# A change to a kernel

A Trainium2 kernel in Tile for eight cores. Each change is traced through the code before it is run; then its result is given, and at the end why.

## The inputs

From the reference program:

~~~python
D_MODEL = 2048
BATCH = 1
SEQ = 512
DEPTH = 1
MEM_LEN = 256
ROPE_THETA = 500000.0
EPS = 1e-6
Q_BLOCK = 128
NEG = -1e30
NSA_HEADS = 16
NSA_KV_HEADS = 4
NSA_HPG = NSA_HEADS // NSA_KV_HEADS
NSA_DK = 96
NSA_DV = 64
NSA_ROT = NSA_DK // 4
CMP_BLOCK = 32
CMP_STRIDE = 16
SEL_BLOCK = 64
SEL_TOPK = 16
WINDOW = 512
MLA_HEADS = 16
MLA_NOPE = 64
MLA_ROPE = 32
MLA_DV = 64
MLA_Q_RANK = 512
MLA_KV_RANK = 256
XA_HEADS = 4
XA_DIM = 128
D_FF = 4 * D_MODEL
SPLITS = (NSA_HEADS * NSA_DK,
          NSA_KV_HEADS * NSA_DK, NSA_KV_HEADS * NSA_DV,
          NSA_KV_HEADS * NSA_DK, NSA_KV_HEADS * NSA_DV,
          NSA_KV_HEADS * NSA_DK, NSA_KV_HEADS * NSA_DV,
          NSA_HEADS * 3,
          MLA_Q_RANK, MLA_KV_RANK, MLA_ROPE,
          D_MODEL, D_MODEL)
D_IN = (NSA_HEADS * NSA_DK + 3 * NSA_KV_HEADS * (NSA_DK + NSA_DV) + NSA_HEADS * 3
        + MLA_Q_RANK + MLA_KV_RANK + MLA_ROPE + 2 * D_MODEL)
kernel_name = 'hybrid_nsa_mla_gated_block'
~~~

The reference program's inputs, by name, type and shape, before any split over the cores:

~~~text
x: bfloat16 [1, 512, 2048]
mem: bfloat16 [1, 256, 2048]
g_mix: bfloat16 [1, 2048]
w_in: bfloat16 [1, 2048, 8400]
cmp_pos_k: bfloat16 [1, 32, 96]
cmp_w1_k: bfloat16 [1, 3072, 96]
cmp_w2_k: bfloat16 [1, 96, 96]
cmp_pos_v: bfloat16 [1, 32, 64]
cmp_w1_v: bfloat16 [1, 2048, 64]
cmp_w2_v: bfloat16 [1, 64, 64]
mla_g_q: bfloat16 [1, 512]
mla_w_uq: bfloat16 [1, 512, 1536]
mla_g_kv: bfloat16 [1, 256]
mla_w_uk: bfloat16 [1, 256, 1024]
mla_w_uv: bfloat16 [1, 256, 1024]
w_o_nsa: bfloat16 [1, 1024, 2048]
w_o_mla: bfloat16 [1, 1024, 2048]
w_out: bfloat16 [1, 2048, 2048]
g_xattn: bfloat16 [1, 2048]
g_mem: bfloat16 [1, 2048]
xa_wq: bfloat16 [1, 2048, 512]
xa_wkv: bfloat16 [1, 2048, 1024]
xa_wo: bfloat16 [1, 512, 2048]
g_mlp: bfloat16 [1, 2048]
w_ff1: bfloat16 [1, 2048, 8192]
w_ff2: bfloat16 [1, 8192, 2048]
g_final: bfloat16 [2048]
~~~

## The kernel

This version passes the check below. Parts that the changes do not touch are left out, as marked.

~~~python
import numpy as np
import ml_dtypes
import concourse.bass as bass
from concourse import mybir
BF = mybir.dt.bfloat16
HF = mybir.dt.float16
F32 = mybir.dt.float32
AF = mybir.ActivationFunctionType
ALU = mybir.AluOpType
AX = mybir.AxisListType
C8 = ("core_a", "core_b", "hbm")
EPS = 1e-6
NEG = -1e30
D = 2048
def input_shard_spec():
    return {
        "w_o_nsa": (None, None, C8),
        "w_o_mla": (None, None, C8),
        "w_out": (None, None, C8),
        "xa_wq": (None, C8, None),
        "xa_wo": (None, None, C8),
        "mla_w_uq": (None, None, C8),
# ... lines 23 to 36 left out
    for tt in range(4):
# ... lines 38 to 47 left out
    def rope(dim):
        inv = (1.0 / (np.float32(500000.0) ** (np.arange(0, dim, 2, dtype=np.float32) / np.float32(dim)))).astype(np.float32)
        ang = np.arange(512, dtype=np.float32)[:, None] * inv[None, :]
        c, s = np.cos(ang), np.sin(ang)
        cc = np.concatenate([c, c], 1).reshape(4, 128, dim).transpose(1, 0, 2)
        ss = np.concatenate([-s, s], 1).reshape(4, 128, dim).transpose(1, 0, 2)
        return cc.reshape(128, -1), ss.reshape(128, -1)
# ... lines 55 to 60 left out
class _Driver:
    def __init__(self, slots):
        self.eng = dict(PE=0.0, ACT=0.0, DVE=0.0, POOL=0.0, SP=0.0)
        self.dma = 2.0
        self.ev = {}
        self.free = {k: [0.0] * n for k, n in slots.items()}
        self.gens = []
        self.n = 0
        self.base = 0.0
        self.end = 0.0
        self.rels = []
        self.sets = []
    def op(self, e, cost):
        t = max(self.eng[e], self.base)
        self.eng[e] = t + cost
        self.end = max(self.end, t + cost)
    def rel(self, r):
        self.rels.append(r)
    def set(self, e):
        self.sets.append((e, None))
    def transfer(self, e, us, lat):
        self.dma = max(self.dma, self.end + 0.5) + us
        self.sets.append((e, self.dma + lat))
    def spawn(self, name, prio, g):
        self.n += 1
        it = dict(name=name, prio=prio, g=g, t=self.end, n=self.n, held=0)
        try:
            it["need"] = next(g)
        except StopIteration:
            return
        self.gens.append(it)
    def lighter(self):
        return "DVE" if self.eng["DVE"] < self.eng["ACT"] else "ACT"
# ... lines 94 to 129 left out
def _n(ap):
    n = 1
    for d in ap.shape[1:]:
        n *= d
    return n
class _Eng:
    def __init__(self, k, eng, name):
        self.k, self.eng, self.name = k, eng, name
# ... lines 138 to 156 left out
def kernel(tc, ins, outs):
    nc = tc.nc
    V, S, T, SY = nc.vector, nc.scalar, nc.tensor, nc.sync
# ... lines 160 to 167 left out
    with st:
        P_ = st.enter_context(tc.sbuf_pool(name="persist", bufs=1))
        W1 = st.enter_context(tc.sbuf_pool(name="work1", bufs=1))
        W2 = st.enter_context(tc.sbuf_pool(name="work2", bufs=2))
        SM = st.enter_context(tc.sbuf_pool(name="small", bufs=4))
# ... lines 173 to 178 left out
        SC = 96.0 ** -0.5
        def acc():
            return psA.tile([128, 512], F32, tag="acc", name="acc")
        def accS():
            return psS.tile([128, 512], F32, tag="s", name="s")
        def fil():
            return psF.tile([128, 512], F32, tag="f", name="f")
        def as16(t, dt=HF):
            return t[:].bitcast(dt)
        def tps(dt=HF):
            return psT.tile([128, 1024], dt, tag="tp", name="tp")
        def sub(t, off, shape, dt=HF, p=128):
            n = 1
            for d in shape:
                n *= d
            e = 2 if dt == F32 else 1
            v = t[0:p, off // 2:off // 2 + n * e]
            if dt != HF:
                v = v.bitcast(dt)
            if len(shape) > 1:
                names = [f"a{i}" for i in range(len(shape))]
                v = v.rearrange("p (" + " ".join(names) + ") -> p " + " ".join(names), **dict(zip(names, shape)))
            return v
        o_all = [P_.tile([128, 8, 2, 256], HF, name=f"oall{h}") for h in range(2)]
        mx_all = [P_.tile([128, 8, 2, 256], HF, name=f"mxall{h}") for h in range(2)]
        h2_all = [P_.tile([128, 8, 516], BF, name=f"h2all{h}") for h in range(2)]
        rs_rcv = [P_.tile([128, 2, 256], BF, name=f"rsrcv{h}") for h in range(2)]
        of = [t[:].rearrange("p a b c -> p (a b c)") for t in o_all]
# ... lines 207 to 216 left out
        KB = 1024
        R0 = P_.tile([128, 8192], HF, name="R0")
        R1 = P_.tile([128, 16384], HF, name="R1")
        R2 = P_.tile([128, 8192], HF, name="R2")
        R3 = P_.tile([128, 8608], HF, name="R3")
        hT = P_.tile([128, 2, 512], F32, name="hT")
# ... lines 223 to 226 left out
        w_om = sub(R0, 4 * KB, [8, 256], BF)
        w_out = sub(R0, 8 * KB, [16, 256], BF)
        xh = sub(R1, 0, [16, 512])
        wg = sub(R1, 16 * KB, [16, 512], BF)
        memt = [sub(R1, 16 * KB, [2048]), hT[:].rearrange("p a b -> p (a b)").bitcast(HF)]
        memT = sub(R1, 20 * KB, [16, 128])
        wkv = sub(R1, 24 * KB, [16, 256], BF)
        wf1 = sub(R1, 0, [16, 1024], BF)
        a1a = sub(R3, 0, [16, 346], BF)
        a1q = sub(R3, 11072, [16, 192], BF)
# ... lines 237 to 239 left out
        w_xo = sub(R3, 12 * KB, [4, 256], BF)
        xT = sub(R3, 14 * KB, [2, 512], BF)
        o = [0]
        def r2(shape, dt=HF, p=128):
            n = (4 if dt == F32 else 2)
            for d in shape:
                n *= d
            off = o[0]
            o[0] += (n + 31) // 32 * 32
            return sub(R2, off, shape, dt, p)
        cT = [r2([6, 256]) for e in range(2)]
        krf = r2([2, 1, 32], F32)
# ... lines 252 to 255 left out
        qmn = r2([2, 2, 2, 96])
        wf2a = sub(R2, 0, [4, 2048], BF)
        cb = P_.tile([128, bft.shape[1]], BF, name="cb")
        cf = P_.tile([128, ft.shape[1]], F32, name="cf")
# ... lines 260 to 271 left out
        identh = P_.tile([128, 128], HF, name="identh")
        sg = P_.tile([128, 4, 512], HF, name="sg")
        sgt = sg[:].rearrange("p a b -> p (a b)")
        kvs = [sub(sgt, h * 960, [2, 240]) for h in range(2)]
        cgs = [sub(sgt, 1920 + h * 848, [2, 106], F32) for h in range(2)]
        qk = P_.tile([128, 4096], HF, name="qk")
# ... lines 278 to 281 left out
        mxs_ = [P_.tile([128, 516], HF, name=f"mxs{h}") for h in range(2)]
        mxs = [t[:, 0:512].rearrange("p (a b) -> p a b", a=2) for t in mxs_]
        h2s = [t[:].bitcast(BF) for t in mxs_]
        oT = [P_.tile([128, 2, 256], HF, name=f"oT{h}") for h in range(2)]
        rss = P_.tile([128, 2, 256], BF, name="rss")
        kx = P_.tile([128, 256], HF, name="kx")
        vx = P_.tile([128, 2, 128], HF, name="vx")
        gF = P_.tile([128, 256], F32, name="gF")
        gfin = P_.tile([8, 256], BF, name="gfin")
        r2s = P_.tile([128, 4], F32, name="r2s")
        gT = P_.tile([128, 48], F32, name="gT")
        rp = P_.tile([128, 4], F32, name="rp")
        E1s = ExitStack()
        E1 = E1s.enter_context(tc.sbuf_pool(name="early", bufs=1))
        E2 = E1s.enter_context(tc.sbuf_pool(name="early2", bufs=2))
        x = ins["x"][0]
        win = ins["w_in"][0]
        def wcols(off, n):
            return win[:, bass.ds(off, n)].rearrange("(k p) c -> p k c", p=128)
        all_recv = [t[:] for t in o_all + mx_all + h2_all + rs_rcv]
        cc = st.enter_context(tc.collective(replica_groups=[list(range(8))], shared_outs=all_recv, sems=30))
        sems = list(cc.sems)
        def rows(ap):
            return ap.rearrange("(k p) -> k p", p=128)
        g42 = E1.tile([48, 128], BF, name="g42")
        gB = E1.tile([128, 768], BF, name="gB")
        w_uq = E1.tile([128, 4, 192], BF, name="w_uq")
        w_uk = E1.tile([128, 2, 128], BF, name="w_uk")
        w_uv = E1.tile([128, 2, 128], BF, name="w_uv")
        w2k = E1.tile([96, 96], BF, name="w2k")
        w2v = E1.tile([64, 64], BF, name="w2v")
        pk = E1.tile([32, 96], BF, name="pk")
        pv = E1.tile([32, 64], BF, name="pv")
        xo = E1.tile([128, 4, 256], BF, name="xo")
        onesf = E1.tile([128, 128], F32, name="onesf")
        rb = E1.tile([128, 512], F32, name="rb")
        qT = E1.tile([96, 2, 512], HF, name="qT")
        kT = E1.tile([96, 2, 512], HF, name="kT")
        vv = E1.tile([128, 4, 3, 64], HF, name="vv")
        vm = E1.tile([128, 4, 128], HF, name="vm")
        kp = E1.tile([96, 2, 512], HF, name="kp")
        vp = E1.tile([64, 2, 512], HF, name="vp")
        gsg = E1.tile([128, 4, 2, 3], F32, name="gsg")
        posT = E1.tile([96, 64], F32, name="posT")
        kccT = E1.tile([96, 31], HF, name="kccT")
        vcc = [E1.tile([16, 64], HF, name=f"vcc{h}") for h in range(2)]
        K = _Driver(dict(A=2, S=2, T=2, O=1, F=1, P=2, PT=2, FS=2, FO=2, U=1, H=1, Q=2, G=2, XR=2))
        TT, VV, SS = T, V, S
        T, V, S = _Eng(K, TT, "PE"), _Eng(K, VV, "DVE"), _Eng(K, SS, "ACT")
        def st_(eng, ev=(), acq=()):
            return (eng, (ev,) if isinstance(ev, str) else tuple(ev), tuple(acq))
        def ld(out, in_, ev=None, us=0.5):
            K.op("SP", 0.06)
            K.dma = max(K.dma, K.end) + us
            if ev:
                K.sets.append((ev, K.dma + 2.0))
            return SY.dma_start(out=out, in_=in_)
        def send(ev, us, dst, src, acq, **kw):
            s = sems.pop(0)
            K.op("POOL", 0.5)
            cc.remote_dma_broadcast_einops(dst, src, remote_sem=s, **kw)
            cc.wait_inc(s, 16, acquire=[acq])
            K.transfer(ev, us, 1.5)
        def kxc(ap, p=128):
            return ap.rearrange("(k p) c -> p k c", p=p)
        def loads0():
            yield st_("SP")
            ld(xt[0], x[0:128, :], "x0", 1.6)
            ld(cb[:], bfd[:], "cb", 0.6)
            ld(g42[0:16, :], rows(ins["g_mix"][0]), "g", 0.05)
            ld(xt[1], x[128:256, :], "x1", 1.6)
            ld(a1a[:, :, 0:240], wcols(pid * 240 + 1536, 240), None, 5.5)
            ld(xt[2], x[256:384, :], "x2", 1.6)
            ld(a1a[:, :, 240:346], wcols(pid * 106 + 3456, 106), "a1", 2.5)
            ld(xt[3], x[384:512, :], "x3", 1.6)
            ld(g42[16:32, :], rows(ins["g_mem"][0]), None, 0.05)
            ld(g42[32:34, :], rows(ins["g_xattn"][0]), None, 0.05)
            ld(g42[34:36, :], rows(ins["g_mlp"][0]), None, 0.05)
            ld(pk[:], ins["cmp_pos_k"][0], None, 0.05)
            ld(pv[:], ins["cmp_pos_v"][0], "misc", 0.05)
            ld(a1q, wcols(pid * 192, 192), "a1q", 4.4)
            ld(cf[:], fd[:], None, 0.9)
            ld(gB[:, 0:512], ins["mla_g_q"][:, :].to_broadcast([128, 512]), None, 0.4)
            ld(gB[:, 512:768], ins["mla_g_kv"][:, :].to_broadcast([128, 256]), "cf", 0.3)
            ld(w_uq[:], kxc(ins["mla_w_uq"][0]), None, 1.1)
            ld(w_uk[:], kxc(ins["mla_w_uk"][0]), None, 0.4)
            ld(w_uv[:], kxc(ins["mla_w_uv"][0]), "wu", 0.4)
            wkvd = ins["xa_wkv"][0]
            ld(memt[0].bitcast(BF), ins["mem"][0, 0:128, :], "mem0", 1.6)
            ld(wkv[:, :, 0:128], kxc(wkvd[:, bass.ds(grp * 128, 128)]), None, 2.9)
            ld(wkv[:, :, 128:256], kxc(wkvd[:, bass.ds(grp * 128 + 512, 128)]), "wkv", 2.9)
            yield st_("SP", ("xh00", "xh01", "xh02", "xh03"))
            ld(memt[1].bitcast(BF), ins["mem"][0, 128:256, :], "mem1", 1.6)
            ld(w2k[:], ins["cmp_w2_k"][0], None, 0.1)
            ld(w2v[:], ins["cmp_w2_v"][0], "w2", 0.1)
            ld(xo[:], x[:, bass.ds(pid * 256, 256)].rearrange("(t p) c -> p t c", p=128), "xo", 0.8)
            ld(gfin[:], ins["g_final"].rearrange("(c f) -> c f", c=8), "gfin", 0.05)
            yield st_("SP", ("a10", "a11", "a12", "a13"))
            ld(w1k, ins["cmp_w1_k"][0].rearrange("(j d) c -> d j c", d=96), None, 2.5)
            ld(w1v, ins["cmp_w1_v"][0].rearrange("(j d) c -> d j c", d=64), "w1", 1.8)
            yield st_("SP", ("q0", "q1", "q2", "q3"))
            ld(w_on, kxc(ins["w_o_nsa"][0]), None, 1.6)
            ld(w_om, kxc(ins["w_o_mla"][0]), "wo", 1.6)
            ld(w_out, kxc(ins["w_out"][0]), "wout", 3.2)
            ld(w_xq, kxc(ins["xa_wq"][0]), None, 0.8)
            ld(w_xo, kxc(ins["xa_wo"][0]), "wx", 0.8)
        def loads1():
            yield st_("SP", ("memkv",))
            ld(wg[:, :, 0:256], wcols(pid * 256 + 4304, 256), None, 3.2)
            ld(wg[:, :, 256:512], wcols(pid * 256 + 6352, 256), "wg", 3.2)
        def loads2():
            yield st_("SP", ("gates",))
            for i in range(8):
                ld(wf1[:, i * 2:(i + 1) * 2, :], kxc(ins["w_ff1"][0][i * 256:(i + 1) * 256, :]), f"wf1{i}", 1.6)
                yield st_("SP", (f"wf1{i}",))
        def loads3():
            yield st_("SP", ("mk1", "mq2", "mq3"))
            w2d = ins["w_ff2"][0]
            for i in range(4):
                ld(wf2a[:, i:i + 1, :], kxc(w2d[i * 128:(i + 1) * 128, :]), f"wf2{i}", 1.6)
                yield st_("SP", (f"wf2{i}",))
            yield st_("SP", ("late",))
            for i in range(4):
                ld(late["wf2b"][:, i:i + 1, :], kxc(w2d[512 + i * 128:640 + i * 128, :]), f"wf2{i + 4}", 1.6)
                yield st_("SP", (f"wf2{i + 4}",))
        late = {}
        I32 = mybir.dt.int32
        def consts():
            yield st_("DVE", "cb")
            V.tensor_copy(identh[:], ident)
            V.memset(onesf[:], 1.0)
            K.set("identh")
            yield st_("PE", "g", "F")
            tp = as16(fil(), BF)
            T.transpose(tp[:, 0:16], g42[0:16, :], ident[0:16, 0:16])
            yield st_("DVE")
            V.tensor_copy(gT[:, 0:16], tp[:, 0:16])
            K.rel("F")
            K.set("gT")
            yield st_("PE", "misc", "F")
            tp = as16(fil(), BF)
            T.transpose(tp[0:96, 0:32], pk[:], ident[0:32, 0:32])
            T.transpose(tp[0:64, 32:64], pv[:], ident[0:32, 0:32])
            T.transpose(tp[:, 64:100], g42[0:36, :], ident[0:36, 0:36])
            yield st_("DVE")
            V.tensor_copy(posT[:, 0:32], tp[0:96, 0:32])
            V.tensor_copy(posT[0:64, 32:64], tp[0:64, 32:64])
            V.tensor_copy(gT[:, 16:36], tp[:, 80:100])
            K.rel("F")
            K.set("posT")
        def rope(x3, c3, s3, half, shape):
            ta = E2.tile(shape, F32, tag="ropea", name="ropea")
            tb = E2.tile(shape, F32, tag="ropeb", name="ropeb")
            V.tensor_tensor(ta[:], x3, c3, ALU.mult)
            V.tensor_tensor(tb[:, :, :, 0:half], x3[:, :, :, half:2 * half], s3[:, :, :, 0:half], ALU.mult)
            V.tensor_tensor(tb[:, :, :, half:2 * half], x3[:, :, :, 0:half], s3[:, :, :, half:2 * half], ALU.mult)
            V.tensor_tensor(x3, ta[:], tb[:], ALU.add)
        def rsqrt(v, n):
            y = SM.tile([128, n], F32, tag=f"rsy{n}", name="rsy")
            a = SM.tile([128, n], F32, tag=f"rsa{n}", name="rsa")
# ... lines 442 to 452 left out
        def x_rows(h):
            ss = SM.tile([128, 2], F32, tag="ss2", name="ss")
# ... lines 455 to 457 left out
            v = SM.tile([128, 2], F32, tag="v2", name="v")
            yy = SM.tile([128, 2], F32, tag="yy2", name="yy")
            a = SM.tile([128, 2], F32, tag="aa2", name="aa")
            p2 = SM.tile([128, 2], F32, tag="p2", name="p2")
            ip = SM.tile([128, 2], F32, tag="ip2", name="ip2")
# ... lines 463 to 486 left out
            yield st_("DVE")
            V.tensor_tensor(rp[:, 2 * h:2 * h + 2], yy[:], ip[:], ALU.mult)
            K.set(f"rp{2 * h}")
            K.set(f"rp{2 * h + 1}")
        def x_stage(h, b):
            hs = slice(h * 256, (h + 1) * 256)
            yield st_("PE", (f"xs{2 * h}", "gT"), "T")
            tp = tps(BF)
# ... lines 495 to 501 left out
            for k in range(4):
                kk_ = b * 4 + k
                S.activation(xh[:, kk_, hs], tp[:, k * 256:(k + 1) * 256], AF.Identity, scale=gT[:, kk_:kk_ + 1])
            K.set(f"xh{h}{b}")
            yield st_("DVE")
            for k in range(4):
                kk_ = b * 4 + k
                V.scalar_tensor_tensor(xl[:, kk_, hs], tp[:, k * 256:(k + 1) * 256], gT[:, kk_:kk_ + 1], xh[:, kk_, hs], ALU.mult, ALU.subtract)
            K.rel("T")
            K.set(f"xl{h}{b}")
        def a1_stage(h, t):
            tt = 2 * h + t
            ps = None
            for e, xx in enumerate((xh, xl)):
                for b in range(4):
                    yield st_("PE", ("a1", f"x{'hl'[e]}{h}{b}"), "S" if ps is None else "")
                    if ps is None:
                        ps = accS()
                    for k in range(b * 4, b * 4 + 4):
                        T.matmul(ps[:, 0:346], xx[:, k, tt * 128:(tt + 1) * 128], a1a[:, k, :], start=(k + e == 0), stop=(k + e == 16))
            yield st_("ACT", f"rp{tt}")
            S.activation(cgs[h][:, t, :], ps[:, 240:346], AF.Identity, scale=rp[:, tt:tt + 1])
            S.activation(kvs[h][:, t, :], ps[:, 0:240], AF.Identity, scale=rp[:, tt:tt + 1])
            K.rel("S")
            K.set(f"a1{tt}")
        def a1_send(h):
            yield st_("POOL", (f"a1{2 * h}", f"a1{2 * h + 1}"))
            send(f"cg{h}", 2.6, cg_all[h], cgs[h], cg_all[h], repeat="R p t c -> S p t R c")
            yield st_("POOL")
            send(f"kv{h}", 2.8, kv_all[h], kvs[h], kv_all[h], repeat="R p t c -> S p t R c")
        def q_stage(h, t):
# ... lines 533 to 543 left out
            qn = E2.tile([128, 1, 2, 96], F32, tag="qn", name="qn")
# ... lines 545 to 549 left out
            qn16 = W2.tile([128, 2, 96], HF, tag="sqb", name="qn16")
# ... lines 551 to 557 left out
            (V.tensor_copy if K.lighter() == "DVE" else S.copy)(qT[:, :, tt * 128:(tt + 1) * 128], tp[0:96, 0:256].rearrange("p (h c) -> p h c", h=2))
# ... lines 559 to 561 left out
        def mla_head(h):
            cv = cg_all[h].rearrange("p t r c -> p t (r c)")
            yield st_("ACT", (f"cg{h}",) + (("mk0", "mq0", "mq1") if h else ()), ("U",))
            ssq = SM.tile([128, 2, 2], F32, tag="ssq", name="ssq")
            rq = P_.tile([128, 2, 2], F32, name=f"rq{h}")
# ... lines 567 to 580 left out
        def mla_kr(h):
            cv = cg_all[h].rearrange("p t r c -> p t (r c)")
            yield st_("DVE", (f"cg{h}", "cf") + (("c0", "c1") if h else ()))
            V.memset(krn[:, :, :, 0:64], 0.0)
            V.tensor_copy(krf[:, :, 0, :], cv[:, :, 816:848])
            rope(krf[:], cbt[:, 2 * h:2 * h + 2, :].unsqueeze(2), sbt[:, 2 * h:2 * h + 2, :].unsqueeze(2), 16, [128, 2, 1, 32])
            V.tensor_copy(krn[:, 0, :, 64:96], krf[:, :, 0, :])
            V.tensor_tensor(krn[:, 1, :, 64:96], krf[:, :, 0, :], krn[:, 0, :, 64:96], ALU.subtract)
            K.set(f"krn{h}")
# ... lines 590 to 656 left out
            (V.tensor_copy if K.lighter() == "DVE" else S.copy)(qmTa[:, :, :, tt * 128:(tt + 1) * 128], tp[0:96, 0:512].rearrange("p (e h c) -> p e h c", e=2, h=2))
            K.rel("A")
            K.set(f"mq{tt}")
        def nsa_prep(h):
            kvv = kv_all[h].rearrange("p t r c -> p t (r c)")
            yield st_("DVE", (f"kv{h}", "cf"))
            kk = E2.tile([128, 2, 3, 96], HF, tag="kk", name="kk")
# ... lines 664 to 689 left out
        def compress(h, which):
# ... lines 691 to 700 left out
            xs = E2.tile([96, 16], F32, tag="gx", name="gx")
            uu = E2.tile([96, 16], F32, tag="gu", name="gu")
            g = E2.tile([96, 16], HF, tag="gg", name="gg")
# ... lines 704 to 729 left out
        def unit(tt, hh, kind):
            nk = tt + 1
            h = tt // 2
            qs_ = slice(tt * 128, (tt + 1) * 128)
            if kind == 2:
                terms = [(qmT[0][:, hh, qs_], kmT[0][:, hh, :]), (qmT[1][:, hh, qs_], kmT[0][:, hh, :]), (qmT[0][:, hh, qs_], kmT[1][:, hh, :])]
# ... lines 736 to 745 left out
            nm = SM.tile([128, 1], F32, tag="nm", name="nm")
            V.tensor_reduce(nm[:], s[:, 0:nk * 128], AX.X, ALU.max, negate=True)
            yield st_("ACT", (), "P")
            p = E2.tile([128, 512], HF, tag="p", name="p")
# ... lines 750 to 754 left out
            for k in range(nk):
                T.transpose(tp[:, k * 128:(k + 1) * 128], p[:, k * 128:(k + 1) * 128], identh[:])
            K.rel("P")
            yield st_("ANY", (), ("PT",))
            pt = E2.tile([128, 512], HF, tag="pt", name="pt")
            (V.tensor_copy if K.lighter() == "DVE" else S.copy)(pt[:, 0:nk * 128], tp[:, 0:nk * 128])
# ... lines 761 to 763 left out
            for k in range(nk):
                v = vm[:, k, hh * 64:(hh + 1) * 64] if kind == 2 else vv[:, k, kind + 1, :]
                T.matmul(o, pt[:, k * 128:(k + 1) * 128], v, start=(k == 0), stop=(k == nk - 1))
            K.rel("PT")
            left[tt] -= 1
            if left[tt] == 0:
                K.set(f"units{tt}")
        def cmp_unit(tt, hh):
# ... lines 772 to 778 left out
            nm = SM.tile([128, 1], F32, tag="nm", name="nm")
            V.tensor_reduce(nm[:], s[:, 0:nb], AX.X, ALU.max, negate=True)
            yield st_("ACT", (), "P")
            p = E2.tile([128, 512], HF, tag="p", name="p")
# ... lines 783 to 785 left out
            tp = tps()
            T.transpose(tp[0:15, 0:128], p[:, 0:15], identh[:])
            if tt >= 2:
                T.transpose(tp[0:16, 128:256], p[:, 15:31], identh[:])
            K.rel("P")
            yield st_("DVE", (), ("PT",))
            pt = E2.tile([128, 512], HF, tag="pt", name="pt")
            V.tensor_copy(pt[0:15, 0:128], tp[0:15, 0:128])
# ... lines 794 to 798 left out
            if tt >= 2:
                T.matmul(ops_[tt][:, 0, hh, :], pt[0:16, 128:256], vcc[1][:], start=False, stop=True)
            K.rel("PT")
            left[tt] -= 1
            if left[tt] == 0:
                K.set(f"units{tt}")
        def attention(tt, prio):
            h, t = tt // 2, tt % 2
            yield st_("DVE", (f"mk{h}",) + ((f"started{tt - 1}",) if tt else ()), "O")
            sums[tt] = P_.tile([128, 4, 2], F32, name=f"sums{tt}")
            ops_[tt] = psO.tile([128, 4, 2, 64], F32, tag="o", name="o")
            left[tt] = 8
            K.set(f"O{tt}")
            K.set(f"started{tt}")
            for kind in (2, 0, 1):
                for hh in range(2):
                    K.spawn(f"att{tt}", prio, unit(tt, hh, kind))
            for hh in range(2):
                K.spawn(f"att{tt}", prio, cmp_unit(tt, hh))
            yield st_("DVE", (f"units{tt}", f"gsg{h}"))
            rs = SM.tile([128, 4, 2], F32, tag="rsum", name="rsum")
            V.reciprocal(rs[:], sums[tt][:])
            for hh in range(2):
                g = gsg[:, tt, hh, :]
                gt = SM.tile([128, 3], F32, tag="gt", name="gt")
                V.tensor_scalar(gt[:], g, 0.5, 0.5, ALU.mult, ALU.add)
                V.tensor_tensor(rs[:, 0:3, hh], rs[:, 0:3, hh], gt[:], ALU.mult)
            if tt == 0:
                V.tensor_scalar(rs[:, 0, :], rs[:, 0, :], valid, None, ALU.mult)
            tmp = W1.tile([128, 4, 128], F32, tag="otmp", name="otmp")
            V.tensor_tensor(tmp[:].rearrange("p k (h c) -> p k h c", h=2), ops_[tt][:], rs[:].unsqueeze(3).to_broadcast([128, 4, 2, 64]), ALU.mult)
            K.rel("O")
            yield st_("DVE")
            on = E2.tile([128, 2, 128], HF, tag="on", name="on")
            V.tensor_tensor(tmp[:, 0, :], tmp[:, 0, :], tmp[:, 1, :], ALU.add)
            V.tensor_tensor(on[:, 0, :], tmp[:, 0, :], tmp[:, 2, :], ALU.add)
            V.tensor_copy(on[:, 1, :], tmp[:, 3, :])
            yield st_("PE", (), "T")
            tp = tps()
            for i in range(2):
                T.transpose(tp[:, i * 128:(i + 1) * 128], on[:, i, :], identh[:])
            yield st_("ACT")
            S.copy(oT[h][:, :, t * 128:(t + 1) * 128], tp[:, 0:256].rearrange("p (i c) -> p i c", i=2))
            K.rel("T")
            K.set(f"att{tt}")
            if t:
                yield st_("POOL", (f"att{tt - 1}",))
                send(f"o{h}", 2.9, o_all[h][:], oT[h][:], o_all[h][:], repeat="R p i c -> S p R i c")
        def gates():
            for tt in range(4):
                yield st_("DVE", (f"rp{tt}", "identh", "a12", "a13"))
                dg = W1.tile([128, 128], F32, tag="gz", name="diag")
                V.tensor_scalar(dg[:], ident, rp[:, tt:tt + 1], None, ALU.mult)
                yield st_("PE", (), "F")
                ps = fil()
                T.matmul(ps[:, 0:128], onesf[:], dg[:], start=True, stop=True)
                yield st_("ACT")
                S.copy(rb[:, tt * 128:(tt + 1) * 128], ps[:, 0:128])
                K.rel("F")
            for m in range(4):
                ps = None
                for b in range(8):
                    yield st_("PE", ["wg", "a12", "a13"] + [f"xh{i}{j}" for i in range(2) for j in range(4)], "" if b else "F")
                    if ps is None:
                        ps = fil()
                    for k in range(b * 2, b * 2 + 2):
                        T.matmul(ps[:], wg[:, k, m * 128:(m + 1) * 128], xh[:, k, :], start=(k == 0), stop=(k == 15))
                yield st_("DVE")
                gz = W1.tile([128, 512], F32, tag="gz", name="gz")
                V.tensor_tensor(gz[:], ps[:], rb[:], ALU.mult)
                K.rel("F")
                yield st_("ACT", ("kv0", "kv1"))
                S.activation(sg[:, m, :], gz[:], AF.Tanh, scale=0.5)
            K.set("sg")
            yield st_("PE", ("xo", "q0", "q1", "q2", "q3", "a12", "a13"), "F")
            K.set("gates")
            tp = as16(fil(), BF)
            for m in range(2):
                for t in range(4):
                    T.transpose(tp[:, m * 512 + t * 128:m * 512 + (t + 1) * 128], xo[:, t, m * 128:(m + 1) * 128], ident)
            yield st_("DVE")
            V.tensor_copy(xT, tp.rearrange("p (m c) -> p m c", m=2))
            K.rel("F")
            K.set("xT")
        def memory():
            for m in range(2):
                yield st_("ACT", (f"mem{m}",))
                ss = SM.tile([128, 1], F32, tag="ss", name="ss")
                S.activation(memT.rearrange("p k c -> p (k c)"), memt[m].bitcast(BF), AF.Square, accum_out=ss[:])
                yield st_("DVE")
                r = SM.tile([128, 1], F32, tag="rs", name="rs")
                V.tensor_scalar(r[:], ss[:], D * EPS, None, ALU.add)
                rsqrt(r[:], 1)
                V.tensor_scalar(memt[m], memt[m].bitcast(BF), r[:], float(D) ** 0.5, ALU.mult, ALU.mult)
                for b in range(2):
                    yield st_("PE", ("posT", "identh"), "F")
                    tp = as16(fil())
                    tv = tp.rearrange("p (k c) -> p k c", k=8)
                    for k in range(8):
                        T.transpose(tv[:, k, :], memt[m][:, (b * 8 + k) * 128:(b * 8 + k + 1) * 128], identh[:])
                    yield st_("DVE")
                    V.tensor_tensor(memT[:, b * 8:b * 8 + 8, :], tv,
                                    gT[:, 16 + b * 8:24 + b * 8].unsqueeze(2).to_broadcast([128, 8, 128]), ALU.mult)
                    K.rel("F")
                yield st_("PE", "wkv", "F")
                ps = fil()
                for k in range(16):
                    T.matmul(ps[:, 0:128], wkv[:, k, 0:128], memT[:, k, :], start=(k == 0), stop=(k == 15))
                yield st_("PE")
                for k in range(16):
                    T.matmul(ps[:, 128:256], memT[:, k, :], wkv[:, k, 128:256], start=(k == 0), stop=(k == 15))
                yield st_("ANY")
                cp = V.tensor_copy if K.lighter() == "DVE" else S.copy
                cp(kx[:, m * 128:(m + 1) * 128], ps[:, 0:128])
                cp(vx[:, m, :], ps[:, 128:256])
                K.rel("F")
            K.set("memkv")
            K.set("kx")
            yield st_("PE", "gfin", "F")
            ps = fil()
            T.matmul(ps[:, 0:256], sel8, gfin[:], start=True, stop=True)
            yield st_("ANY")
            V.tensor_copy(gF[:], ps[:, 0:256])
            K.rel("F")
        def partial_ss(src, dst, t1):
            sq = W2.tile([128, 2, 256], BF, tag="sqb", name="sq")
            S.activation(sq[:], src, AF.Square)
            for t in range(2):
                for m in range(2):
                    T.matmul(dst[:, t:t + 1], sq[:, m, t * 128:(t + 1) * 128], ones1, start=(m == 0), stop=(m == 1))
        def tail(h):
            hs = slice(h * 256, (h + 1) * 256)
            for m in range(2):
                ps = None
                for ab, w in ((0, w_on), (1, w_om)):
                    yield st_("PE", ("wo", f"o{h}", "sg"), "" if ab else "A")
                    if ps is None:
                        ps = acc()
                    for r in range(8):
                        T.matmul(ps[:, ab * 256:(ab + 1) * 256], w[:, r, m * 128:(m + 1) * 128], o_all[h][:, r, ab, :], start=(r == 0), stop=(r == 7))
                yield st_("DVE", (), "H")
                tt_ = W1.tile([128, 512], F32, tag="t1", name="t1")
                t1, t2 = tt_[:, 0:256], tt_[:, 256:512]
                V.scalar_tensor_tensor(t1, sg[:, m, hs], 1.0, ps[:, 0:256], ALU.add, ALU.mult)
                V.scalar_tensor_tensor(t2, sg[:, 2 + m, hs], 1.0, ps[:, 256:512], ALU.add, ALU.mult)
                V.tensor_tensor(mxs[h][:, m, :], t1, t2, ALU.add)
                K.rel("A")
                K.rel("H")
            yield st_("POOL")
            send(f"mx{h}", 2.9, mx_all[h][:], mxs[h], mx_all[h][:], repeat="R p i c -> S p R i c")
            ps = None
            for m in range(2):
                yield st_("PE", (f"mx{h}", "wout", "xT"), "" if m else "A")
                if ps is None:
                    ps = acc()
                for k in range(16):
                    T.matmul(ps[:, m * 256:(m + 1) * 256], w_out[:, k, m * 128:(m + 1) * 128], mx_all[h][:, k // 2, k % 2, :], start=(k == 0), stop=(k == 15))
            yield st_("DVE", (), "H")
            V.scalar_tensor_tensor(hT[:, :, hs], ps[:].rearrange("p (m c) -> p m c", m=2), 0.5, xT[:, :, hs], ALU.mult, ALU.add)
            hgf = W1.tile([128, 2, 256], F32, tag="t1", name="hgf")
            hg = W1.tile([128, 2, 2, 256], BF, tag="hg", name="hg")
            for m in range(2):
                V.tensor_scalar(hgf[:, m, :], hT[:, m, hs], gT[:, 32 + m:33 + m], None, ALU.mult)
            K.rel("A")
            yield st_("ACT", (), "Q")
            S.copy(hg[:, 0], hgf[:])
            sq = W2.tile([128, 2, 256], BF, tag="sqb", name="sq")
            S.activation(sq[:], hT[:, :, hs], AF.Square)
            yield st_("DVE")
            V.tensor_tensor(hg[:, 1], hgf[:], hg[:, 0], ALU.subtract)
            yield st_("PE", (), "A")
            pss = acc()
            for t in range(2):
                for m in range(2):
                    T.matmul(pss[:, t:t + 1], sq[:, m, t * 128:(t + 1) * 128], ones1, start=(m == 0), stop=(m == 1))
            K.rel("Q")
            yield st_("DVE", ("kv0", "kv1", "kT1", "kp1"))
            V.tensor_copy(qs[h][:, :, 128].rearrange("p (d q) -> p d q", q=2), pss[:, 0:2].unsqueeze(1).to_broadcast([128, 4, 2]))
            K.rel("A")
            for i in range(2):
                yield st_("PE", "wx", "A")
                ps = acc()
                for j in range(2):
                    hd = 2 * i + j
# ... lines 983 to 988 left out
            K.rel("H")
            yield st_("POOL")
            send(f"qr{h}", 1.5, q_rcv[h], qs[h], q_rcv[h], rearrange="R p S c -> S p R c")
            yield st_("DVE", (f"qr{h}",))
            qf = SM.tile([128, 129], F32, tag="qf", name="qf")
            V.tensor_reduce(qf[:], q_rcv[h].rearrange("p r c -> p c r"), AX.X, ALU.add)
            ss = qf[:, 128:129]
            qx = SM.tile([128, 2, 128], BF, tag="qx", name="qx")
# ... lines 997 to 999 left out
            yield st_("PE", "kx", "F")
            s = fil()
            for e in range(2):
                T.matmul(s[:, 0:256], qx[:, e, :], kx[:], start=(e == 0), stop=(e == 1))
            rx = SM.tile([128, 1], F32, tag="rx", name="rx")
# ... lines 1005 to 1007 left out
            nm = SM.tile([128, 1], F32, tag="nmx", name="nm")
# ... lines 1009 to 1011 left out
            p = W2.tile([128, 256], HF, tag="sqb", name="px")
            sm = SM.tile([128, 1], F32, tag="smx", name="smx")
            S.activation(p[:], s[:, 0:256], AF.Exp, bias=nm[:], scale=rx[:], accum_out=sm[:])
            yield st_("DVE")
            V.reciprocal(sm[:], sm[:])
            V.tensor_scalar(p[:], p[:], sm[:], None, ALU.mult)
            K.rel("F")
            yield st_("PE", (), "F")
            tp = as16(fil())
            for m in range(2):
                T.transpose(tp[:, m * 128:(m + 1) * 128], p[:, m * 128:(m + 1) * 128], identh[:])
            K.rel("Q")
            yield st_("DVE", (), "Q")
            pt = W2.tile([128, 256], HF, tag="sqb", name="ptx")
            V.tensor_copy(pt[:], tp[:, 0:256])
            K.rel("F")
            yield st_("PE", (), "F")
            ps = fil()
            for m in range(2):
                T.matmul(ps[:, 0:128], vx[:, m, :], pt[:, m * 128:(m + 1) * 128], start=(m == 0), stop=(m == 1))
# ... lines 1032 to 1034 left out
            K.rel("F")
            yield st_("POOL")
            send(f"ox{h}", 0.8, ox_all[h], oxs[h], ox_all[h], repeat="R p c -> S p R c")
            yield st_("PE", (f"ox{h}", "wx"), "A")
            ps = acc()
            for m in range(2):
                for k in range(4):
                    T.matmul(ps[:, m * 256:(m + 1) * 256], w_xo[:, k, m * 128:(m + 1) * 128],
                             ox_all[h][:, 2 * k:2 * k + 2, :].rearrange("p q c -> p (q c)"), start=(k == 0), stop=(k == 3))
            yield st_("DVE", (), "Q")
            V.tensor_tensor(hT[:, :, hs], ps[:].rearrange("p (m c) -> p m c", m=2), hT[:, :, hs], ALU.add)
            for m in range(2):
                V.tensor_scalar(h2s[h][:, m * 256:(m + 1) * 256], hT[:, m, hs], gT[:, 34 + m:35 + m], None, ALU.mult)
            K.rel("A")
            sq = W2.tile([128, 2, 256], BF, tag="sqb", name="sq")
            S.activation(sq[:], hT[:, :, hs], AF.Square)
            yield st_("PE", (), "A")
            pss = acc()
            for t in range(2):
                for m in range(2):
# ... lines 1055 to 1057 left out
            hl = W2.tile([128, 2, 2], BF, tag="hl", name="hl")
# ... lines 1059 to 1061 left out
            K.rel("A")
            yield st_("POOL")
            send(f"h2{h}", 2.9, h2_all[h][:], h2s[h], h2_all[h][:], repeat="R p c -> S p R c")
            yield st_("ACT", (), "Q")
            hb = W2.tile([128, 2, 256], BF, tag="sqb", name="hb")
            S.copy(hb[:], hT[:, :, hs])
            yield st_("PE", (), "A")
            tp = as16(acc(), BF)
            for t in range(2):
                for m in range(2):
# ... lines 1072 to 1075 left out
            K.rel("A")
            send(f"rs{h}", 0.4, rs_rcv[h][:], rss[:], rs_rcv[h][:], rearrange="R (S a) t c -> S (R a) t c", sizes={"a": 16})
        def open_late():
            yield st_("DVE", ("att0", "att1", "att2", "att3", "xT", "kx"))
            E1s.close()
            L = st.enter_context(tc.sbuf_pool(name="late", bufs=1))
            L2 = st.enter_context(tc.sbuf_pool(name="late2", bufs=2))
            late.update(L=L, L2=L2, wf2b=L.tile([128, 4, 2048], BF, name="wf2b"))
            K.set("late")
        y = sub(qk, 0, [8, 512], BF)
        def ff1(h):
            hs = slice(h * 256, (h + 1) * 256)
            yield st_("DVE", f"h2{h}")
            ssr = SM.tile([128, 2], F32, tag="ssr", name="ssr")
# ... lines 1090 to 1092 left out
            for f in range(8):
                ps = None
                for b in range(4):
                    yield st_("PE", ["att3"] + [f"wf1{i}" for i in range(8)], "" if b else "S")
                    if ps is None:
                        ps = accS()
                    for k in range(b * 4, b * 4 + 4):
                        T.matmul(ps[:, 0:256], wf1[:, k, f * 128:(f + 1) * 128], h2_all[h][:, k // 2, (k % 2) * 256:(k % 2 + 1) * 256], start=(k == 0), stop=(k == 15))
                yield st_("DVE")
                rl = late["L2"].tile([128, 256], BF, tag="rl", name="rl") if "L2" in late else W2.tile([128, 256], BF, tag="sqb", name="rl")
                S.activation(rl[:], ps[:, 0:256], AF.Relu)
                V.tensor_tensor(y[:, f, hs], rl[:], rl[:], ALU.mult)
                K.rel("S")
            K.set(f"y{h}")
        def ff2(tt):
            yield st_("ACT", (f"y{tt // 2}", "late"), ("FS",))
            fs = late["L2"].tile([128, D], BF, tag="fs", name="fs")
            for c in range(4):
                ps = None
                for b in range(2):
                    yield st_("PE", [f"wf2{i}" for i in range(8)], "" if b else "T")
                    if ps is None:
                        ps = tps()[:].bitcast(F32)
                    for f in range(b * 4, b * 4 + 4):
                        T.matmul(ps, y[:, f, tt * 128:(tt + 1) * 128], (late["wf2b"] if b else wf2a)[:, f % 4, c * 512:(c + 1) * 512], start=(f == 0), stop=(f == 7))
                yield st_("ANY")
                if K.lighter() == "DVE":
                    V.tensor_scalar(fs[:, c * 512:(c + 1) * 512], ps, r2s[:, tt:tt + 1], None, ALU.mult)
                else:
                    S.activation(fs[:, c * 512:(c + 1) * 512], ps, AF.Identity, scale=r2s[:, tt:tt + 1])
                K.rel("T")
            yield st_("POOL")
            send(f"ff{tt}", 1.5, ff_rcv[tt], fs[:], ff_rcv[tt], rearrange="R (S a) c -> S (R a) c", sizes={"a": 16})
            K.rel("FS")
        def final(tt):
            h, t = tt // 2, tt % 2
            yield st_("PE", (f"ff{tt}", f"rs{h}"), ("A", "FO"))
            ps = acc()
            T.matmul(ps[:, 0:256], ident, rs_rcv[h][:, t, :], start=True, stop=False)
            for c in range(8):
                T.matmul(ps[:, 0:256], wsel[:, 112 - 16 * c:240 - 16 * c], ff_rcv[tt][:, c * 256:(c + 1) * 256], start=False, stop=(c == 7))
            yield st_("ACT")
            junk = late["L"].tile([128, 256], BF, tag="junkf", name="junkf")
            ss = SM.tile([128, 1], F32, tag="ssf", name="ssf")
# ... lines 1137 to 1140 left out
            rf = SM.tile([128, 1], F32, tag="rf", name="rf")
            V.tensor_scalar(rf[:], ps[:, 256:257], 1.0 / D, EPS, ALU.mult, ALU.add)
            rsqrt(rf[:], 1)
            fo = late["L2"].tile([128, 256], BF, tag="fo", name="fo")
            V.scalar_tensor_tensor(fo[:], ps[:, 0:256], rf[:], gF[:], ALU.mult, ALU.mult)
            K.rel("A")
            yield st_("POOL")
            send(f"fin{tt}", 1.5, fin[tt], fo[:], fin[tt], repeat="R p f -> S p R f")
            K.rel("FO")
            yield st_("SP", f"fin{tt}")
            for c in range(8):
                ld(out[0, tt * 128:(tt + 1) * 128, c * 256:(c + 1) * 256].rearrange("(r a) f -> a r f", a=16),
# ... lines 1153 to 1167 left out
            K.spawn(f"mla{h}", pr, mla_kr(h))
            K.spawn(f"mla{h}", pr, mla_head(h))
            for t in range(2):
                K.spawn(f"mla{h}", pr, mla_c(h, t))
            K.spawn(f"mla{h}", pr, mla_k(h))
            for t in range(2):
                K.spawn(f"mla{h}", pr, mla_q(h, t))
            K.spawn(f"cmp{h}", pr, compress(h, "k"))
            K.spawn(f"cmp{h}", pr, compress(h, "v"))
        for tt in range(4):
            K.spawn(f"q{tt}", -1, q_stage(tt // 2, tt % 2))
        K.spawn("attn0", -2, attention(0, -2))
        K.spawn("attn1", -2, attention(1, -2))
        K.spawn("attn2", 2, attention(2, 2))
        K.spawn("attn3", 3, attention(3, 3))
        K.spawn("gates", 1, gates())
        K.spawn("memory", -3, memory())
        K.spawn("tail0", -4, tail(0))
        K.spawn("tail1", 1, tail(1))
        K.spawn("late", 3, open_late())
        K.spawn("ff10", 14, ff1(0))
        K.spawn("ff11", 16, ff1(1))
        for tt in range(4):
            K.spawn(f"ff2{tt}", 15 + tt // 2, ff2(tt))
            K.spawn(f"fin{tt}", 5, final(tt))
        ET = mybir.EngineType
        with tc.manual_schedule(engines={ET.PE, ET.Activation, ET.DVE, ET.Pool, ET.SP}):
            K.run(nc)
~~~

## The check

Each version is built for the chip and then run in the instruction-level simulator with its race detector on. The run must end, and the outputs must be finite and agree with the reference within bounds. A version can fail by a data race, a semaphore race, a deadlock, NaN or inf, wrong values, a read of memory that it has not written, or a refusal by the build. The simulator fills memory that was never written with NaN and refuses most reads of bytes that still belong to an earlier tile. Tile gives a tile its slot at its first write; tiles of one tag take their slots in the order in which the code first writes them, while other ready work may be reordered; a deadlock over slots is found when the kernel is built.

## Change 1, to the kernel above

~~~diff
--- before.py
+++ after.py
@@ -330,12 +330,12 @@
         T, V, S = _Eng(K, TT, "PE"), _Eng(K, VV, "DVE"), _Eng(K, SS, "ACT")
         def st_(eng, ev=(), acq=()):
             return (eng, (ev,) if isinstance(ev, str) else tuple(ev), tuple(acq))
-        def ld(out, in_, ev=None, us=0.5):
-            K.op("SP", 0.06)
+        def ld(out, in_, ev=None, us=0.5, q=None):
+            K.op("SP" if q is None else "ACT", 0.06)
             K.dma = max(K.dma, K.end) + us
             if ev:
                 K.sets.append((ev, K.dma + 2.0))
-            return SY.dma_start(out=out, in_=in_)
+            return (SY if q is None else nc.scalar).dma_start(out=out, in_=in_)
         def send(ev, us, dst, src, acq, **kw):
             s = sems.pop(0)
             K.op("POOL", 0.5)
@@ -390,20 +390,20 @@
             ld(wg[:, :, 0:256], wcols(pid * 256 + 4304, 256), None, 3.2)
             ld(wg[:, :, 256:512], wcols(pid * 256 + 6352, 256), "wg", 3.2)
         def loads2():
-            yield st_("SP", ("gates",))
+            yield st_("ACT", ("sg0", "sg1"))
             for i in range(8):
-                ld(wf1[:, i * 2:(i + 1) * 2, :], kxc(ins["w_ff1"][0][i * 256:(i + 1) * 256, :]), f"wf1{i}", 1.6)
-                yield st_("SP", (f"wf1{i}",))
+                ld(wf1[:, i * 2:(i + 1) * 2, :], kxc(ins["w_ff1"][0][i * 256:(i + 1) * 256, :]), f"wf1{i}", 1.6, S)
+                yield st_("ACT", (f"wf1{i}",))
         def loads3():
-            yield st_("SP", ("mk1", "mq2", "mq3"))
+            yield st_("ACT", ("mk1", "mq2", "mq3"))
             w2d = ins["w_ff2"][0]
             for i in range(4):
-                ld(wf2a[:, i:i + 1, :], kxc(w2d[i * 128:(i + 1) * 128, :]), f"wf2{i}", 1.6)
-                yield st_("SP", (f"wf2{i}",))
-            yield st_("SP", ("late",))
+                ld(wf2a[:, i:i + 1, :], kxc(w2d[i * 128:(i + 1) * 128, :]), f"wf2{i}", 1.6, S)
+                yield st_("ACT", (f"wf2{i}",))
+            yield st_("ACT", ("late",))
             for i in range(4):
-                ld(late["wf2b"][:, i:i + 1, :], kxc(w2d[512 + i * 128:640 + i * 128, :]), f"wf2{i + 4}", 1.6)
-                yield st_("SP", (f"wf2{i + 4}",))
+                ld(late["wf2b"][:, i:i + 1, :], kxc(w2d[512 + i * 128:640 + i * 128, :]), f"wf2{i + 4}", 1.6, S)
+                yield st_("ACT", (f"wf2{i + 4}",))
         late = {}
         I32 = mybir.dt.int32
         def consts():
@@ -844,8 +844,9 @@
             if t:
                 yield st_("POOL", (f"att{tt - 1}",))
                 send(f"o{h}", 2.9, o_all[h][:], oT[h][:], o_all[h][:], repeat="R p i c -> S p R i c")
-        def gates():
-            for tt in range(4):
+        def gates(h):
+            hs = slice(h * 256, (h + 1) * 256)
+            for tt in range(2 * h, 2 * h + 2):
                 yield st_("DVE", (f"rp{tt}", "identh", "a12", "a13"))
                 dg = W1.tile([128, 128], F32, tag="gz", name="diag")
                 V.tensor_scalar(dg[:], ident, rp[:, tt:tt + 1], None, ALU.mult)
@@ -855,23 +856,25 @@
                 yield st_("ACT")
                 S.copy(rb[:, tt * 128:(tt + 1) * 128], ps[:, 0:128])
                 K.rel("F")
-            for m in range(4):
+            for mm in range(2):
                 ps = None
-                for b in range(8):
-                    yield st_("PE", ["wg", "a12", "a13"] + [f"xh{i}{j}" for i in range(2) for j in range(4)], "" if b else "F")
-                    if ps is None:
-                        ps = fil()
-                    for k in range(b * 2, b * 2 + 2):
-                        T.matmul(ps[:], wg[:, k, m * 128:(m + 1) * 128], xh[:, k, :], start=(k == 0), stop=(k == 15))
+                for m in (2 * mm, 2 * mm + 1):
+                    for b in range(4):
+                        yield st_("PE", ["wg", "a12", "a13"] + [f"xh{h}{j}" for j in range(4)], "" if ps is not None else "F")
+                        if ps is None:
+                            ps = fil()
+                        for k in range(b * 4, b * 4 + 4):
+                            T.matmul(ps[:, (m % 2) * 256:(m % 2 + 1) * 256], wg[:, k, m * 128:(m + 1) * 128], xh[:, k, hs], start=(k == 0), stop=(k == 15))
                 yield st_("DVE")
-                gz = W1.tile([128, 512], F32, tag="gz", name="gz")
-                V.tensor_tensor(gz[:], ps[:], rb[:], ALU.mult)
+                gz = W1.tile([128, 2, 256], F32, tag="gz", name="gz")
+                V.tensor_tensor(gz[:], ps[:].rearrange("p (m c) -> p m c", m=2), rb[:, hs].unsqueeze(1).to_broadcast([128, 2, 256]), ALU.mult)
                 K.rel("F")
                 yield st_("ACT", ("kv0", "kv1"))
-                S.activation(sg[:, m, :], gz[:], AF.Tanh, scale=0.5)
-            K.set("sg")
+                S.activation(sg[:, 2 * mm:2 * mm + 2, hs], gz[:], AF.Tanh, scale=0.5)
+                if mm:
+                    K.set(f"sg{h}")
+        def xrows_t():
             yield st_("PE", ("xo", "q0", "q1", "q2", "q3", "a12", "a13"), "F")
-            K.set("gates")
             tp = as16(fil(), BF)
             for m in range(2):
                 for t in range(4):
@@ -931,12 +934,12 @@
             for m in range(2):
                 ps = None
                 for ab, w in ((0, w_on), (1, w_om)):
-                    yield st_("PE", ("wo", f"o{h}", "sg"), "" if ab else "A")
+                    yield st_("PE", ("wo", f"o{h}"), "" if ab else "A")
                     if ps is None:
                         ps = acc()
                     for r in range(8):
                         T.matmul(ps[:, ab * 256:(ab + 1) * 256], w[:, r, m * 128:(m + 1) * 128], o_all[h][:, r, ab, :], start=(r == 0), stop=(r == 7))
-                yield st_("DVE", (), "H")
+                yield st_("DVE", (f"sg{h}",), "H")
                 tt_ = W1.tile([128, 512], F32, tag="t1", name="t1")
                 t1, t2 = tt_[:, 0:256], tt_[:, 256:512]
                 V.scalar_tensor_tensor(t1, sg[:, m, hs], 1.0, ps[:, 0:256], ALU.add, ALU.mult)
@@ -944,15 +947,17 @@
                 V.tensor_tensor(mxs[h][:, m, :], t1, t2, ALU.add)
                 K.rel("A")
                 K.rel("H")
-            yield st_("POOL")
-            send(f"mx{h}", 2.9, mx_all[h][:], mxs[h], mx_all[h][:], repeat="R p i c -> S p R i c")
+                yield st_("POOL")
+                send(f"mx{h}{m}", 1.5, mx_all[h][:, :, m, :], mxs[h][:, m, :], mx_all[h][:, :, m, :], repeat="R p c -> S p R c")
             ps = None
             for m in range(2):
-                yield st_("PE", (f"mx{h}", "wout", "xT"), "" if m else "A")
-                if ps is None:
-                    ps = acc()
-                for k in range(16):
-                    T.matmul(ps[:, m * 256:(m + 1) * 256], w_out[:, k, m * 128:(m + 1) * 128], mx_all[h][:, k // 2, k % 2, :], start=(k == 0), stop=(k == 15))
+                for kk in range(2):
+                    yield st_("PE", (f"mx{h}{kk}", "wout", "xT"), "" if m + kk else "A")
+                    if ps is None:
+                        ps = acc()
+                    for r in range(8):
+                        k = 2 * r + kk
+                        T.matmul(ps[:, m * 256:(m + 1) * 256], w_out[:, k, m * 128:(m + 1) * 128], mx_all[h][:, r, kk, :], start=(r + kk == 0), stop=(r + kk == 8))
             yield st_("DVE", (), "H")
             V.scalar_tensor_tensor(hT[:, :, hs], ps[:].rearrange("p (m c) -> p m c", m=2), 0.5, xT[:, :, hs], ALU.mult, ALU.add)
             hgf = W1.tile([128, 2, 256], F32, tag="t1", name="hgf")
@@ -1180,7 +1185,9 @@
         K.spawn("attn1", -2, attention(1, -2))
         K.spawn("attn2", 2, attention(2, 2))
         K.spawn("attn3", 3, attention(3, 3))
-        K.spawn("gates", 1, gates())
+        K.spawn("gates0", 0, gates(0))
+        K.spawn("xT", 0, xrows_t())
+        K.spawn("gates1", 3, gates(1))
         K.spawn("memory", -3, memory())
         K.spawn("tail0", -4, tail(0))
         K.spawn("tail1", 1, tail(1))
~~~

### Trace

1. The hunks in order:
 - `ld` gains `q`; a non-None `q` issues from `nc.scalar` and charges ACT.
 - `loads2` and `loads3` move to ACT; `loads2` waits on `("sg0", "sg1")` instead of `gates`. They touch R1 (`wf1`), R2 (`wf2a`) and `wf2b`.
 - `gates` becomes `gates(h)`; it touches psF, `rb`, `sg` and the W1 tag `gz`.
 - `xrows_t` is split off and writes `xT` in R3.
 - `tail` moves its `sg` wait from PE to DVE.
 - `tail` sends `mx` once per `m` under `mx{h}{m}`, and the `w_out` matmuls run by `kk`.
 - The spawns become `gates0` (0), `xT` (0) and `gates1` (3).

2. `ld(..., 1.6, S)`: `S` is the `_Eng` object, not None, so `nc.scalar.dma_start` is called. These are plain DRAM-to-SBUF copies with no cast. The Trainium skill's DMA page gives plain DMAs to SP or ACT. Legal.

3. `wf1` is `sub(R1, 0, [16, 1024], BF)`: 32768 bytes, the whole of R1. Loads 0 to 3 cover `xh` (bytes 0 to 16383), loads 4 to 7 cover `wg`. Are all readers issued before the load? `sg0` and `sg1` are set after all `gates` matmuls, and `wg` itself waits on `memkv`. The old `gates` event also required `q0` to `q3`; the new pair does not. `q_stage` is partly left out. Its weights `a1q` are requested well before `wg`, and its priority is -1 against 3 for `gates1`. The loss is real but unlikely to matter.

4. Gate matmuls: for `mm=0`, m=0 writes columns 0:256 with start at k=0 and stop at k=15, then m=1 writes 256:512. The second start clears the bank's written-bits but not the data, and the first group is already finished. 512 fp32 is 2048 bytes, one bank. Sound. The multiply reads `[128,2,256]` and broadcasts `rb[:, hs]`; the tanh writes `sg[:, 2*mm:2*mm+2, hs]`. Shapes agree.

5. `tail` flags: `start=(r + kk == 0)` holds only at kk=0, r=0. `stop=(r + kk == 8)` holds only at kk=1, r=7, since kk=0 reaches 7 at most. The indices k=2r+kk cover 0 to 15 once. The m=1 group opens after m=0 ends. Correct.

6. Sends: previously cg, kv, o, mx, qr, ox, h2 and rs twice each is 16, plus 4 `ff` and 4 `fin`, so 24. Now 26, within `sems=30`. Source `mxs[h][:, m, :]` is `[128,256]` and destination `mx_all[h][:, :, m, :]` is `[128,8,256]`, matching `R p c -> S p R c`. The two sends write disjoint bytes, and each `kk` waits on its own event.

7. Does `tail` holding slot A while waiting for `sg{h}` block the gates? `gates(h)` takes only F, and `wg` depends on `memory`, which also takes only F in its printed lines. No cycle there.

8. `xT` occupies R3 bytes 14336 to 16383, inside `a1q` (11072 to 17215). `xrows_t` still waits for `q0` to `q3`, `a12` and `a13`, so those readers are issued first.

9. What did `xT` imply before? It was set at the end of the single `gates`, so `open_late`, which waits on `xT` and then calls `E1s.close()`, also waited for every reader of `rb` and `onesf`, both E1 tiles. Now `xT` implies nothing about `gates1`. The remaining waits are `att0` to `att3` and `kx`. Attention 3 ends late, so `gates1` probably finishes earlier, but no line orders it.

10. Now the tag `gz`: `W1` has `bufs=1`, and both `dg` and `gz` use that tag. Before, one generator wrote diag 0, then PE read it, then `S.copy`, and only then diag 1; the single slot was always free in emission order. Now two generators use it. Which driver slot guards it? The acquisitions in `gates(h)` are only F, taken after `dg` is written: `yield st_("DVE", (f"rp{tt}", "identh", "a12", "a13"))` acquires nothing. By contrast `t1` is guarded by H and `sqb` mostly by Q.

11. First trips: both generators wait on `a12` and `a13`, so both become ready together once `rp0` and `rp2` are set. `gates0` emits diag 0 on DVE and then yields for PE with F. `gates1` has nothing to wait for and may emit diag 2 on DVE at once. Diag 2 needs the single `gz` slot, which is freed only when PE's `T.matmul(ps[:, 0:128], onesf[:], dg[:]...)` has read diag 0.

12. Can that matmul be held behind DVE work issued after diag 2? F has one driver slot and `memory` takes it at priority -3: its transposes on PE are followed by a DVE `tensor_tensor`, then `K.rel("F")`. If diag 0 and diag 2 are emitted in that window, the DVE queue is diag 0, diag 2, memory's multiply. PE's diag-0 matmul comes after F is released, hence waits for the multiply in its bank if psF has one buffer (its pool line is left out). The multiply stands behind diag 2, diag 2 waits for the matmul: a cycle.

13. Does it depend on `memory` alone? No. Any PE work emitted between diag 2 and the diag-0 matmul that waits for a DVE instruction behind diag 2 closes the same cycle. The priority -1 `q_stage` and the priority -2 attention may both go ahead of `gates0` (0) on PE. `tc.manual_schedule` lists PE and DVE, so each issues its instructions in the order written, and neither queue can pass the blocked entry.

14. Does the later `gz` use meet the same hazard? `gates1`'s `gz` follows 32 matmuls taken after F is released, so `gates0`'s tanh is normally emitted by then. The early diagonals are the dangerous part. `run` is left out, so whether its order interleaves them is not certain, but priority 3 does not forbid using an idle DVE.

15. Arithmetic, shapes, flags and semaphore count hold. The weakest points are the unguarded single `gz` slot shared by two generators, met early and leading to a slot deadlock, then the lost ordering of `E1s.close()` after `gates1`, then the lost `q` wait. The forecast is a deadlock over `gz`, with a pass possible if the driver's order happens to keep the two generators apart.

Verdict before the run: it deadlocks (chance of passing: 36 in 100).

### Result

The version deadlocked.

~~~text
concourse.bass_interp.DeadlockException: Deadlock detected!
Tile diag_831 (needed by I-832, InstTensorScalarPtr from kernel.py::155) is waiting for a slot of tag 'gz' of pool 'work1' (bufs=1); all of that tag's slots are held by diag_828.
If the tiles on a line above must be live at the same time, raise bufs= for their tag or give some of them another tag.
Core 0, ins I-841, InstTensorCopy from kernel.py::155 deadlocked waiting for instruction I-832, InstTensorScalarPtr from kernel.py::155 to start in instruction I-841
Core 0, ins I-842, InstTensorCopy from kernel.py::155 deadlocked waiting for instruction I-841, InstTensorCopy from kernel.py::155 to start in instruction I-842
Core 0, ins I-897, InstTensorScalarPtr from kernels/tile_own_ba
~~~

## Trying a fix

Step 11 found it: diag_831, needed by I-832, waits for the only `gz` slot, held by diag_828; I-841 and I-842 queue behind. The message is cut at I-897. `gates1` must start after `sg0`. Steps 3 and 9 lost the `q0` to `q3` and close orderings; these return too.

~~~diff
--- before.py
+++ after.py
@@ -391,5 +391,5 @@
             ld(wg[:, :, 256:512], wcols(pid * 256 + 6352, 256), "wg", 3.2)
         def loads2():
-            yield st_("ACT", ("sg0", "sg1"))
+            yield st_("ACT", ("sg0", "sg1", "q0", "q1", "q2", "q3"))
             for i in range(8):
                 ld(wf1[:, i * 2:(i + 1) * 2, :], kxc(ins["w_ff1"][0][i * 256:(i + 1) * 256, :]), f"wf1{i}", 1.6, S)
@@ -848,5 +848,5 @@
             hs = slice(h * 256, (h + 1) * 256)
             for tt in range(2 * h, 2 * h + 2):
-                yield st_("DVE", (f"rp{tt}", "identh", "a12", "a13"))
+                yield st_("DVE", (f"rp{tt}", "identh", "a12", "a13") + (("sg0",) if h else ()))
                 dg = W1.tile([128, 128], F32, tag="gz", name="diag")
                 V.tensor_scalar(dg[:], ident, rp[:, tt:tt + 1], None, ALU.mult)
@@ -1082,5 +1082,5 @@
             send(f"rs{h}", 0.4, rs_rcv[h][:], rss[:], rs_rcv[h][:], rearrange="R (S a) t c -> S (R a) t c", sizes={"a": 16})
         def open_late():
-            yield st_("DVE", ("att0", "att1", "att2", "att3", "xT", "kx"))
+            yield st_("DVE", ("att0", "att1", "att2", "att3", "xT", "kx", "sg1"))
             E1s.close()
             L = st.enter_context(tc.sbuf_pool(name="late", bufs=1))
~~~

`sg0` is set after the last tanh of `gates0`, so every `gz` tile then has its reader issued before the next write. `gates1` waits holding no driver slot, and nothing in `gates0` needs `gates1`, so no new cycle arises. No tile or semaphore is added. The remaining risk is a fault hidden by the deadlock, in the split `mx` sends or the loads on ACT, whose aliases are partly left out. Chance of passing: 77 in 100.

The patched version passed the check.

The run confirms that the patched version builds and passes the check; it was not run on a chip. The patch cures the fault but adds more order than needed: all of `gates1` waits for the last tanh of `gates0`, which gives up interleaving the two halves. The split by `h` and the two events stay. The waits on `q0` to `q3` and on `sg1` in `open_late` were not tested alone, so their need is not proven.

## Why change 1 failed

Two tiles of one tag with a single slot (bufs=1 for the tag) must have the first one's last use placed where it can run before the second write. The one old `gates()` generator protected these lines: it emitted each matmul, copy or tanh before the next `gz` write. Splitting it removed that order, and F, taken only for the matmul, did not replace it. The wait on `sg0` restores it across the generators. The message shows the slot wait and the DVE copies held behind I-832; it is cut before it names what keeps the reader of diag_828 from running, so that last link of the cycle is inferred.

On a chip. The build stops while the instructions are being ordered, so no program exists and nothing reaches a chip.

The trace in hindsight. The forecast of a deadlock over `gz` was right. Steps 10 and 11 decided it and hold. Step 12's choice of `memory`'s multiply as the blocked entry was a guess: the message shows copies, I-841 and I-842, which fits step 13's wider form. Steps 11 and 14 rest on `run`, which is left out, for the interleaving. The lost ordering of `E1s.close()` after `gates1` and the lost `q` wait are both restored in the patched version; no run shows that either made the check fail.

To carry over. When one generator is split into two that the driver may interleave, check every tag that both write: where more of its tiles can be live at once than its bufs, hold a driver slot, of which there are no more than bufs, from before the write until the last reader is emitted, or make one generator wait for the other's last reader, or raise bufs or give some of the tiles another tag. A guard taken only for the reader leaves the second write free to come first, which deadlocks where the first tile's reader then waits for something behind that write.
